# A change to a kernel

A Trainium2 kernel in Tile. Each change is traced through the code before it is run; then its result is given, and at the end why.

## The inputs

From the reference program:

~~~python
D_MODEL = 1024
BATCH = 1
SEQ = 1024
DEPTH = 1
CHUNK = 64
N_MEM = 256
HEAD_DIM = 64
D_MIX = D_MODEL
FOX_HEADS = D_MIX // 2 // HEAD_DIM
CHK_HEADS = D_MIX // 2 // HEAD_DIM
D_FOX = FOX_HEADS * HEAD_DIM
D_CHK = CHK_HEADS * HEAD_DIM
LEFT_CHUNKS = 8
BAND = (LEFT_CHUNKS + 1) * CHUNK
MAX_REL = 128
N_REL = 2 * MAX_REL + 1
Q_BLOCK = 128
MEM_HEADS = 4
MEM_HEAD_DIM = D_MODEL // MEM_HEADS
D_FF = 4 * D_MODEL
EPS = 1e-6
D_IN = 3 * D_FOX + FOX_HEADS + 3 * D_CHK
kernel_name = 'hybrid_fox_chunkrel_memxattn_block'
_drawn_inputs = setup_inputs
def setup_inputs(seed: int = 0) -> dict:
    key = jax.random.key(seed)
    ks = jax.random.split(key, 24)
    f32 = jnp.float32
    def w(k, shape, fan_in):
        return jax.random.normal(k, shape, f32) * fan_in ** -0.5
    def gain(k, n):
        return 1.0 + 0.05 * jax.random.normal(k, (DEPTH, n), f32)
    return {
        'x': jax.random.normal(ks[0], (BATCH, SEQ, D_MODEL), f32),
        'mem': jax.random.normal(ks[1], (BATCH, N_MEM, D_MODEL), f32),
        'w_in': w(ks[2], (DEPTH, D_MODEL, D_IN), D_MODEL),
        'b_fgt': 3.0 + 0.1 * jax.random.normal(ks[3], (DEPTH, FOX_HEADS), f32),
        'rel_bias': 0.2 * jax.random.normal(ks[4], (DEPTH, CHK_HEADS, N_REL), f32),
        'g_fox_out': gain(ks[5], D_FOX),
        'g_chk_out': gain(ks[6], D_CHK),
        'w_out': w(ks[7], (DEPTH, D_MIX, D_MODEL), D_MIX),
        'g_mix_pre': gain(ks[8], D_MODEL),
        'g_mix_post': gain(ks[9], D_MODEL),
        'g_mem_kv': gain(ks[10], D_MODEL),
        'w_mq': w(ks[11], (DEPTH, D_MODEL, D_MODEL), D_MODEL),
        'w_mk': w(ks[12], (DEPTH, D_MODEL, D_MODEL), D_MODEL),
        'w_mv': w(ks[13], (DEPTH, D_MODEL, D_MODEL), D_MODEL),
        'w_mo': w(ks[14], (DEPTH, D_MODEL, D_MODEL), D_MODEL),
        'g_mem_pre': gain(ks[15], D_MODEL),
        'g_mem_post': gain(ks[16], D_MODEL),
        'w_ff1': w(ks[17], (DEPTH, D_MODEL, D_FF), D_MODEL),
        'w_ff2': w(ks[18], (DEPTH, D_FF, D_MODEL), D_FF),
        'g_ff_pre': gain(ks[19], D_MODEL),
        'g_ff_post': gain(ks[20], D_MODEL),
    }
def setup_inputs(seed=0):
    import zlib
    import numpy as np
    out = dict(_drawn_inputs(seed))
    spreads = {}
    factors = {}
    for name, (base, spread) in spreads.items():
        noise = np.random.default_rng([zlib.crc32(name.encode()), seed]).standard_normal(out[name].shape)
        drawn = base * np.exp(spread * noise) if base else spread * noise
        out[name] = __import__('jax').numpy.asarray(drawn.astype(out[name].dtype))
    for name, factor in factors.items():
        out[name] = (out[name] * factor).astype(out[name].dtype)
    return out
~~~

## The kernel

This version passes the check below. Parts that the changes do not touch are left out, as marked.

~~~python
import math
from contextlib import ExitStack
import concourse.bass as bass
import concourse.tile as tile
from concourse import mybir
from concourse.masks import make_identity
F32 = mybir.dt.float32
F32R = mybir.dt.float32r
BF16 = mybir.dt.bfloat16
AF = mybir.ActivationFunctionType
ALU = mybir.AluOpType
PSUM = bass.MemoryType.PSUM
DRAM = bass.MemoryType.DRAM
P = 128
S = 1024
D = 1024
KC = D // P
TB = S // P
HT = 512
# ... lines 20 to 25 left out
class Tokens:
    def __init__(self, flow, n):
        self.flow, self.free = flow, [0.0] * n
    def ready(self, n=1):
        return len(self.free) >= n and sorted(self.free)[n - 1] <= self.flow.now
# ... lines 31 to 35 left out
class Flow:
    def __init__(self):
        self.now = self.end = 0.0
        self.free = dict.fromkeys(("V", "S", "G", "D"), 0.0)
        self.waiting = {e: [] for e in self.free}
# ... lines 41 to 43 left out
    def put(self, eng, at, cost, call, then=None, level=0):
        self.count += 1
        self.waiting[eng].append((level, at, self.count, cost, call, then))
    def load(self, at, call, then=None, took=4.5):
        self.put("D", at, 0.55, call, then and (lambda end: then(end + took)))
    def chain(self, at, parts, then=None, level=2):
        if not parts:
            return then and then(at)
        eng, cost, call = parts[0]
        more = lambda end: self.chain(end + (2.5 if eng == "D" else 0.05), parts[1:], then, level)
        self.put(eng, at, cost, call, more, level)
# ... lines 55 to 72 left out
        self.now = t
    def run(self, streams, more=lambda: False):
# ... lines 75 to 91 left out
        last = self.now
        self.upto(math.inf)
        self.now = last
# ... lines 95 to 99 left out
def build(ctx, tc, nc, out, t):
    def pool(name, bufs=1, space=None, stack=ctx, **kw):
        if space is not None:
            kw["space"] = space
        return stack.enter_context(tc.tile_pool(name=name, bufs=bufs, reuse_waits="tile", **kw))
# ... lines 105 to 107 left out
    up = pool("u4")
    psp = pool("ps", space=PSUM)
    dr = pool("dr", space=DRAM)
# ... lines 111 to 117 stand in the diff
            m = KC // self.per
            self.h = [u4(f"{name}_hi{i}", (P, self.per, n)) for i in range(m)]
            self.l = [u4(f"{name}_lo{i}", (P, self.per, n)) for i in range(m)]
        def hi(self, kc, cs=slice(None)):
            return self.h[kc // self.per][:, kc % self.per, cs]
        def lo(self, kc, cs=slice(None)):
            return self.l[kc // self.per][:, kc % self.per, cs]
    def mm3(ps, lh, ll, rh, rl, start, stop, more=False):
        nc.tensor.matmul(ps, lh, rh, start=start, stop=False, skip_group_check=more)
        nc.tensor.matmul(ps, lh, rl, start=False, stop=False, skip_group_check=more)
        nc.tensor.matmul(ps, ll, rh, start=False, stop=stop, skip_group_check=more)
    def rstd_of(ss, name):
        r = small.tile([P, 1], F32, tag="rstd", bufs=8, name=name)
        if ss.shape[1] > 1:
            nc.vector.tensor_reduce(r, ss, axis=mybir.AxisListType.X, op=ALU.add)
            ss = r
        nc.gpsimd.tensor_scalar(r, ss, EPS, None, op0=ALU.add)
# ... lines 135 to 142 left out
    ones = const.tile([P, P], F32, name="ones")
    nc.vector.memset(ones, 1.0)
    bfgt = const.tile([P, 8], F32, name="bfgt")
# ... lines 146 to 152 stand in the diff
    rd = dr.tile([8, 768], F32, name="rd")
    md = [dr.tile([P, D], F32, name=f"md{b}") for b in range(2)]
    cd = dr.tile([8, S], F32, name="cd")
    p1s = ExitStack()
    p1 = pool("p1", stack=p1s)
    def gain(p, src, name, tag="gbc"):
        g = p.tile([P, D], F32, tag=tag, bufs=2, name=name)
        nc.sync.dma_start(g, src.to_broadcast([P, D]))
        return g
    rows = []
    def bias_rows(part):
        if part == 0:
            rows.extend(p1.tile([8, 768], F32, tag="sp", bufs=5, name=k) for k in ("rrow", "rsrc"))
# ... lines 166 to 170 left out
        nc.vector.tensor_copy(rrow[:, 0:511], rrow[:, 511:512].to_broadcast([8, 511]))
    fcol = p1.tile([P, TB, 8], F32, tag="fcol", name="fcol")
    ORDER = tuple((kind, pr) for kind in "fc" for pr in range(4))
# ... lines 174 to 180 stand in the diff
        return all(flow.past(seen.get(k, math.inf)) for k in keys)
    def mark(key):
# ... lines 183 to 188 left out
    class Stock:
        def __init__(self):
            self.blocks = []
            for n, (kind, pr) in enumerate(ORDER):
# ... lines 193 to 195 left out
                self.blocks.append((("q", n), t["w_qk"][b], [P, KC, P]))
                if n > 3:
                    self.blocks.append((("v", n), t["w_v"][n - 4], [P, KC, P]))
# ... lines 199 to 225 left out
        def load(self, n=1):
            for _ in range(n):
                key, src, shape = self.to_load.pop(0)
                raw = wp.tile(shape, F32, tag="wraw", bufs=3, name="wraw" + "_".join(map(str, key)))
                nc.sync.dma_start(raw, src)
                self.raw[key] = raw
                self.to_split.append(key)
        def hi(self, key):
            raw, nm = self.raw[key], "_".join(map(str, key))
            home, shape = self.home.get(key, "w"), list(raw.shape)
# ... lines 236 to 243 left out
        def lo(self, key, eng, half=None):
# ... lines 245 to 258 left out
        def done(self, key):
# ... lines 260 to 262 left out
        def pump(self):
# ... lines 264 to 278 left out
            while self.to_split and there(("raw", self.to_split[0])):
# ... lines 280 to 282 left out
                if not free[home].ready(n):
# ... lines 284 to 286 left out
                self.to_split.pop(0)
                vec = key[0] not in "qkv" and (key[0] != "mk" or key[1] % 2)
                self.turned += 1
                def halves(at, key=key, eng="V" if vec else "G"):
                    e = nc.vector if eng == "V" else nc.gpsimd
                    last = lambda end: (seen.__setitem__(key, end), free["raw"].give(end))
                    if eng == "V":
                        flow.put(eng, at, 1.22, lambda: self.lo(key, e), last, 1)
                    else:
                        flow.put(eng, at, 1.3, lambda: self.lo(key, e, 0), lambda end: flow.put(
                            eng, end, 1.3, lambda: self.lo(key, e, 1), last, 2), 2)
# ... lines 298 to 304 stand in the diff
        parts = [
            rows_,
            lambda: vec.tensor_scalar(l, z, -1.0, None, op0=ALU.mult),
            lambda: vec.tensor_tensor(l, l, z, op=ALU.min),
            lambda: act.activation(e, l, AF.Exp),
            lambda: vec.tensor_scalar(u, e, 1.0, None, op0=ALU.add),
            lambda: act.activation(l, u, AF.Ln),
            lambda: vec.scalar_tensor_tensor(e, u, 1.0, e, op0=ALU.subtract, op1=ALU.subtract),
            lambda: act.activation(u, l, AF.Exp, scale=-1.0),
            lambda: vec.tensor_tensor(e, e, u, op=ALU.mult),
            lambda: vec.tensor_sub(e, e, l),
            lambda: vec.scalar_tensor_tensor(e, z, 0.0, e, op0=ALU.min, op1=ALU.add)]
        trs_ = []
        def turn(g):
            tr = mm_tile([8, 4, P], f"ftr{g}", "tr")
            for j in range(4):
                nc.tensor.transpose(tr[:, j, :], e[:, g * 4 + j, :], ident)
            trs_.append(tr)
# ... lines 323 to 330 stand in the diff
    groups = lambda n: (3, 2, 1, 0) if ORDER[n][0] == "f" else range(4)
    units = [(n, a, g) for n, a in heads for g in groups(n)]
    class Biases:
        def __init__(self):
            self.left = list(heads)
        def pump(self):
            while self.left and free["bias"].ready():
                n, a = self.left[0]
                kind, pr = ORDER[n]
                if kind == "f" and not there("gates"):
                    break
                self.left.pop(0)
                free["bias"].take()
                h = pr * 2 + a
                def load(n=n, a=a, kind=kind, h=h):
                    bt = bias[n, a] = p1.tile([P, S], F32, tag="bias", bufs=2, name=f"bias{kind}{h}")
                    if kind == "f":
                        nc.sync.dma_start(bt, cd[h:h + 1, :].to_broadcast([P, S]))
                    else:
                        row = rd[h:h + 1, :]
                        nc.sync.dma_start(bt[:, 0:640], bass.AP(tensor=row.tensor, offset=row.offset,
                                                                ap=[[1, P], [1, 640]]))
# ... lines 353 to 368 left out
    def score_steps():
        ready = {}
# ... lines 371 to 373 left out
        for n, a in heads:
            kind, pr = ORDER[n]
            h = pr * 2 + a
            for g in groups(n):
                probs[n, a, g] = {}
                for q in (1, 0) if kind == "f" else (0, 1):
                    i = 2 * g + q
                    nm = f"{kind}{h}g{g}{i}"
                    b0 = block_range(kind, i)
                    nk = (i + 1 - b0) * P
                    k0, boff = b0 * P, 0 if kind == "f" else 640 - nk
# ... lines 385 to 388 left out
                    for j, (o, w) in enumerate(pieces):
                        wide = max(w, 256)
                        last = j == len(pieces) - 1
# ... lines 392 to 397 left out
                            tile_ = p1.tile([P, S], F32, tag="sp", bufs=5, name=f"sp{nm}")
                        sp = tile_ if g > 1 else tile_[:, q * HT:(q + 1) * HT]
# ... lines 400 to 437 left out
    def key_steps(n, g):
        kind = ORDER[n][0]
        lo = [block_range(kind, i) for i in (2 * g, 2 * g + 1)]
        kbs = list(range(lo[0], 2 * g + 2))
        out = []
        for c in range(0, len(kbs), 2):
            slots = [(j, q) for j in range(2) for q in range(2)]
            outside = lambda: [m for m, (j, q) in enumerate(slots) if not lo[q] <= kbs[c + j] <= 2 * g + q]
# ... lines 446 to 449 left out
    def turn_steps():
        for n, a, g in units:
            for c, (kbs, slots, dead) in enumerate(key_steps(n, g)):
                yield (0.109 * (4 - len(dead)),
                       lambda: there(("p", n, a, g, 0), ("p", n, a, g, 1)) and free["tr"].ready() and free["p"].ready())
                free["tr"].take()
                free["p"].take()
                nm = f"{n}{a}{g}{c}"
# ... lines 458 to 465 stand in the diff
                        k = kbs[j] - b0
                        nc.tensor.transpose(tr[:, m, :], sp[:, k * P:(k + 1) * P], ident)
                def split(at, ph=ph, pl=pl, tr=tr, live=live, whole=whole):
                    def done(end):
                        whole(end)
                        free["tr"].give(end)
                    flow.put("V", at, 0.56 if dead else 0.7, lambda: nc.vector.tensor_sub(pl[:, live, :], tr[:, live, :],
# ... lines 473 to 479 stand in the diff
        landed = [all_of(("od", k), 32) for k in range(2)]
        for n, a, g in units:
            kind, pr = ORDER[n]
            h = pr * 2 + a
# ... lines 484 to 498 stand in the diff
                    else:
                        v = vs2[n][kb // 4][:, kb % 4, a, :]
# ... lines 501 to 523 stand in the diff
                    free["u4"].give(flow.end)
    def all_of(key, m, then=None):
        count = [m, 0.0]
        def one(at):
            count[0] -= 1
            count[1] = max(count[1], at)
            if count[0] == 0:
                seen[key] = count[1]
                if then:
                    then(count[1])
        return one
    def project_steps(what, n, part, ths=(0, 1)):
        kind, pr = ORDER[n]
        u = 3 if what == "v" else 2
        for th in ths:
            cs = slice(th * HT, (th + 1) * HT)
            for kc in range(KC):
# ... lines 541 to 566 left out
                    kl[n, a] = p1.tile([P, S], F32R, tag="klo", bufs=4, name=f"kl{n}{a}")
            both = []
            for a, (own, oth) in enumerate(HALVES):
                def last(at, both=both):
# ... lines 571 to 573 left out
                if what == "q":
                    pv = ps.rearrange("p (a b) -> p a b", b=P)[:, :, ::1 if kind == "f" else -1]
                    dst = qs[n, a].rearrange("p (a b) -> p a b", b=P)[:, th * 4:th * 4 + 4, :]
                    hi = lambda dst=dst, pv=pv, own=own: nc.scalar.activation(dst[own], pv[own], AF.Copy, scale=-0.125)
                    lo = lambda dst=dst, pv=pv, own=own, oth=oth: nc.vector.scalar_tensor_tensor(
                        dst[oth], pv[own], -0.125, f(dst[own]), op0=ALU.mult, op1=ALU.subtract)
                    flow.put("S", flow.end, 0.6, hi, lambda at, lo=lo, last=last: flow.put(
                        "V", at, 0.7, lo, lambda end: (last(end), part(end)), 1), 1)
                else:
                    d, l = kd[n, a], kl[n, a]
                    hi = lambda d=d, ps=ps, own=own, cs=cs: nc.scalar.activation(d[own, cs], ps[own], AF.Copy)
                    lo = lambda d=d, l=l, ps=ps, own=own, cs=cs: nc.vector.tensor_sub(l[own, cs], ps[own], f(d[own, cs]))
                    copy = lambda x, own=own, oth=oth, cs=cs: nc.sync.dma_start(f(x[oth, cs]), f(x[own, cs]))
                    def then(at, lo=lo, last=last, copy=copy, d=d, l=l):
                        flow.load(at, lambda: copy(d), part, 2.3)
                        flow.put("V", at, 0.7, lo, lambda end: (last(end), flow.load(
                            end, lambda: copy(l), part, 2.3)), 1)
                    flow.put("S", flow.end, 0.6, hi, then, 1)
        if 1 in ths:
# ... lines 593 to 599 stand in the diff
            turn(g)
# ... lines 601 to 607 stand in the diff
            for th in range(2):
                yield 0.436, lambda: there(("vt", n, th)) and free["tr"].ready()
                free["tr"].take()
                tr = mm_tile([P, 4, P], f"vtr{n}{th}", "tr")
                for b in range(4):
                    nc.tensor.transpose(tr[:, b, :], vt[n][:, th * HT + b * P:th * HT + (b + 1) * P], ident)
                src = tr.rearrange("p b (a d) -> p b a d", d=64)
                dst = vs2[n][th]
                def lo(at, src=src, dst=dst, key=("v", n, th)):
                    flow.put("V", at, 0.7, lambda: nc.vector.tensor_sub(
                        dst[:, :, :, 64:128], src, f(dst[:, :, :, 0:64])),
                        lambda end: (free["tr"].give(end), seen.__setitem__(key, end)), 1)
                flow.put("S", flow.end, 0.6, lambda src=src, dst=dst: nc.scalar.activation(
                    dst[:, :, :, 0:64], src, AF.Copy), lo, 1)
# ... lines 622 to 624 left out
        for k in range(0, KC, 2):
# ... lines 626 to 630 left out
            tr = mm_tile([P, 2, 2, P], f"tr_mem{k}", "tr")
# ... lines 632 to 634 left out
            src = tr.rearrange("p a q b -> p a (q b)")
            i, o = k // mT.per, k % mT.per
            dh, dl = mT.h[i][:, o:o + 2, :], mT.l[i][:, o:o + 2, :]
            def lo(at, src=src, dh=dh, dl=dl, k=k):
                flow.put("V", at, 0.7, lambda: nc.vector.tensor_sub(dl, src, f(dh)),
                         lambda end: (free["tr"].give(end), seen.__setitem__(("mT", k), end)), 1)
            flow.put("S", flow.end, 0.6, lambda src=src, dh=dh: nc.scalar.activation(dh, src, AF.Copy), lo, 1)
        for _ in range(2):
            free["raw"].give(flow.end)
    def mem_norm():
        g = raw_tile("g_mem_kv")
        nc.sync.dma_start(g, t["g_mem_kv"].to_broadcast([P, D]))
        for b in range(2):
# ... lines 648 to 651 left out
                junk = p1.tile([P, D], BF16, tag="ph", bufs=2, name=f"junkm{b}")
# ... lines 653 to 657 left out
            store = lambda xt=xt, b=b: nc.sync.dma_start(md[b], xt)
# ... lines 659 to 685 left out
                     lambda at, nb=nb, ps=ps: flow.put("V", at, 0.43, lambda: nc.vector.tensor_sub(
                         km.lo(nb), ps, f(km.hi(nb))), free["mm"].give, 1), 1)
        keep.append(km)
    def memory_value_steps(keep):
        mT = mem_in[2]
        vh, vl = [], []
        for nh, bank in enumerate(("mm", "s")):
            cs = slice(nh * HT, (nh + 1) * HT)
            ps = []
            for kp in range(4):
                for m in range(2):
# ... lines 697 to 709 left out
                    for j in range(2):
                        kc = kp * 2 + j
                        mm3(ps[m], mT.hi(kc, ms), mT.lo(kc, ms), wh[:, j, :], wl[:, j, :], kc == 0, kc == KC - 1)
                    if kp == 3:
                        flow.put("S", flow.end, 0.6, lambda m=m, p=ps[m], cs=cs: nc.scalar.activation(vh[m][:, cs], p, AF.Copy),
                                 lambda at, m=m, p=ps[m], cs=cs, bank=bank: flow.put("V", at, 0.7, lambda: nc.vector.tensor_sub(
                                     vl[m][:, cs], p, f(vh[m][:, cs])), free[bank].give, 1), 1)
                stock.done(("mv", nh, kp))
        for _ in range(4):
# ... lines 719 to 722 left out
    class Outputs:
        def __init__(self):
            self.left = [(th, g) for g in range(2) for th in range(2)]
        def pump(self):
            while self.left:
                th, g = self.left[0]
# ... lines 729 to 735 stand in the diff
            yh = [u4(f"yT_hi{th}{g}{i}", (P, 2, HT)) for i in range(2)]
# ... lines 737 to 744 stand in the diff
                adds = [lambda o=o: nc.vector.tensor_add(sq, sq, o) for o in
# ... lines 746 to 752 stand in the diff
            for i in range(2):
                for j in range(2):
# ... lines 755 to 772 stand in the diff
            yield 0.5, lambda: there(("sq", th, g)) and free["pv"].ready()
            free["pv"].take()
            sq = parts[th, g][2]
            rs = parts["rs", th, g] = small.tile([P, 4], F32, tag="rs4", bufs=4, name=f"rs{th}{g}")
            ps = mm_tile([P, 4], f"ssh{th}{g}", "pv")
# ... lines 778 to 780 left out
            def add(rs=rs, ps=ps):
                nc.vector.tensor_scalar(rs, ps, EPS, None, op0=ALU.add)
            def root(at, rs=rs, key=("rs", th, g)):
                free["pv"].give(at)
                flow.put("G", at, 1.1, lambda: nc.gpsimd.tensor_tensor(rs, rs, mhalf[:, 0:4], op=ALU.pow), mark(key))
            flow.put("V", flow.end, 0.16, add, root)
# ... lines 787 to 798 left out
        for _ in range(4):
# ... lines 800 to 802 left out
    class Rows:
        def __init__(self):
            self.left = [("w", n) for n in range(TB)] + [("m", n) for n in range(4)]
        def pump(self):
            while self.left and free["xt"].ready():
                nm, n = self.left[0]
# ... lines 809 to 812 left out
                def load(nm=nm, n=n):
                    xin[nm, n] = p2.tile([P, D], F32, tag="xt", bufs=2, name=f"xt{nm}{n}")
                    nc.sync.dma_start(xin[nm, n], t["x"][n * P:(n + 1) * P, :] if nm == "w" else x1d[n])
                flow.load(flow.now, load, mark(("xt", nm, n)))
    def close_row(nm, n, at, dst, gnext, then):
# ... lines 818 to 822 left out
        def add():
            x = xin[nm, n]
            nc.vector.scalar_tensor_tensor(x, y, r[0], x, op0=ALU.mult, op1=ALU.add)
        def store(end):
# ... lines 827 to 829 left out
                    ("V", 1.3, lambda: nc.vector.scalar_tensor_tensor(y, xin[nm, n], r[1], gains[gnext],
                                                                      op0=ALU.mult, op1=ALU.mult))]
            flow.chain(end, rest, lambda t_: (free["xt"].give(t_), then(t_)), 1)
        def wait(end):
            if ("xt", nm, n) in seen:
                flow.put("V", max(end, seen["xt", nm, n]), 1.3, add, store, 1)
            else:
                flow.put("G", end + 0.5, 0.0, lambda: None, wait)
        flow.put("G", at, 0.95, lambda: root(0, ss[:, 0:1], ss[:, 1:2]), wait, 1)
    stored = [all_of(("yd", th), 8) for th in range(2)]
    class Back:
        def __init__(self):
            self.left = [0, 1]
        def pump(self):
            while self.left and there(("yd", self.left[0])) and free["u4"].ready(6) and (
# ... lines 845 to 847 left out
                done = all_of(("yb", th), 4)
                for b in range(4):
                    flow.load(flow.now, lambda b=b, th=th: nc.sync.dma_start(ys["w", th][0][b], yd[th * 4 + b]), done)
    def y_half(name):
        return p1.tile([P, HT], F32R, tag="klo", bufs=4, name=name)
    def mix_steps(g):
        for th, nh in ((0, 0), (0, 1), (1, 0), (1, 1)):
# ... lines 855 to 885 left out
                                  ("V", 0.7, lambda: nc.vector.tensor_tensor(yc, yc, gains["mix"][:, cs], op=ALU.mult))]
# ... lines 887 to 901 left out
    def row_steps(nm, th, dst, name):
        for a in (0, 2):
            for k in range(0, KC, 2):
# ... lines 905 to 917 left out
                src = tr.rearrange("p a q b -> p a (q b)")
# ... lines 919 to 922 left out
                    flow.put("V", at, 0.7, lambda: nc.vector.tensor_sub(dl, src, f(dh)),
                             lambda end: (free[bk].give(end), seen.__setitem__(key, end)))
                flow.put("S", flow.end, 0.6, lambda src=src, dh=dh: nc.scalar.activation(dh, src, AF.Copy), lo)
        for _ in range(4):
# ... lines 927 to 947 left out
                             "V", at, 0.7, lambda: nc.vector.scalar_tensor_tensor(
                                 b, ps, 0.0625, f(a), op0=ALU.mult, op1=ALU.subtract),
                             lambda end: (free["mm"].give(end), seen.__setitem__(key, end))))
        for _ in range(8):
            free["u4"].give(flow.end)
    def memory_score_steps():
        for th in range(2):
# ... lines 955 to 981 left out
        for th in range(2):
# ... lines 983 to 990 left out
                    tr = mm_tile([P, 2, 2, P], f"mtr{th}{h}{b2}", "tr")
# ... lines 992 to 998 left out
                                 "V", at, 0.7, lambda: nc.vector.tensor_sub(dl, tr, f(dh)),
                                 lambda end: (free["tr"].give(end), seen.__setitem__(key, end))))
    def memory_out_steps():
        for th in range(2):
# ... lines 1003 to 1012 left out
                    ps = mm_tile([P, HT], f"mo{th}{h}{nb}", "pv")
# ... lines 1014 to 1020 left out
                                 "V", at, 0.7, lambda: nc.vector.tensor_sub(ol, ps, f(oh)),
                                 lambda end: (free["pv"].give(end), done(end))))
                free["pt"].give(flow.end)
        for _ in range(8):
            free["u4"].give(flow.end)
    def product_steps(th, nhs):
        for nh in nhs:
# ... lines 1028 to 1030 left out
            for kp, b in first + [(kp, b) for kp in (2, 3) for b in range(4)]:
# ... lines 1032 to 1041 left out
                oh, ol = outs[th, kp]
# ... lines 1043 to 1046 left out
                if kp == 3:
                    y, ss = (x[b] for x in ys["m", th])
                    both = []
# ... lines 1050 to 1055 left out
                    flow.put("V", flow.end, 0.7, lambda y=y, p=ps[b], cs=cs: nc.vector.tensor_tensor(
                        y[:, cs], p, gains["memo"][:, cs], op=ALU.mult), left)
# ... lines 1058 to 1079 left out
        for _ in range(16):
# ... lines 1081 to 1098 left out
    with tc.manual_schedule():
# ... lines 1100 to 1103 left out
        def load_xt(th, kp, cut=False):
# ... lines 1105 to 1108 left out
        def load_wv(g, i, cut=False):
            a, b = WV[g][i]
            shape = [P, b - a, 264 if g == 0 else 256]
# ... lines 1112 to 1120 left out
                r = p1.tile([P, D], F32, tag="bias" if b % 4 else "sp", bufs=2 if b % 4 else 5, name=f"x_{b}")
            nc.sync.dma_start(r, t["x"][b * P:(b + 1) * P, :])
            xrow.append(r)
        for _ in zip(load_xt(0, 0, True), load_wv(0, 0, True)):
# ... lines 1125 to 1137 left out
        def wv_split(g, i, eng, cut=False):
# ... lines 1139 to 1148 left out
            both = [(w[0][:, j, :], w[1][:, j, :]) for j in range(n)]
            return (both, lambda: part(slice(1, n))) if cut else both
        hT = [Act(f"hT{h}") for h in range(2)]
        def plain_split(th, kc):
            x, g = xf[th][kc // 2][:, kc % 2, :], gp[:, kc:kc + 1]
            h, l = hT[th].hi(kc), hT[th].lo(kc)
            nc.scalar.activation(h, x, AF.Copy, scale=g)
            nc.vector.scalar_tensor_tensor(l, x, g, f(h), op0=ALU.mult, op1=ALU.subtract)
        ssx = [small.tile([P, 4], F32, tag="ss4", bufs=2, name=f"ss4{th}") for th in range(2)]
        def square(b):
            junk = p1.tile([P, D], BF16, tag="ph", bufs=2, name=f"junk{b}")
            nc.scalar.activation(junk, xrow[b], AF.Square, scale=1.0 / 32.0, accum_out=ssx[b // 4][:, b % 4:b % 4 + 1])
        rt = []
        def root(th):
            r = rall[:, th * 4:th * 4 + 4]
            nc.gpsimd.tensor_scalar(r, ssx[th], EPS, None, op0=ALU.add)
            nc.gpsimd.tensor_tensor(r, r, mhalf[:, 0:4], op=ALU.pow)
            d = p1.tile([P, 4, P], F32, tag="ph", bufs=2, name=f"diag{th}")
            for b in range(4):
                nc.vector.tensor_scalar(d[:, b, :], ident, r[:, b:b + 1], 1.0, op0=ALU.mult, op1=ALU.mult)
            return d
# ... lines 1170 to 1176 stand in the diff
            x = xf[th][kc // 2][:, kc % 2, :]
            nc.vector.scalar_tensor_tensor(x, x, gp[:, kc:kc + 1], rt[th], op0=ALU.mult, op1=ALU.mult)
        def norm_split(th, kc):
            x = xf[th][kc // 2][:, kc % 2, :]
            h, l = hT[th].hi(kc), hT[th].lo(kc)
            nc.scalar.activation(h, x, AF.Copy)
            nc.vector.tensor_sub(l, x, f(h))
        def value_banks(g, th):
            tags = (("mm", "s"), ("tr", "pv"))[g]
            n = 264 if g == 0 else 256
            return [mm_tile([P, n], f"v{g}{th}{b}", tags[b // 2]) for b in range(4)]
        def value_part(banks, th, w, kcs):
            for kc in kcs:
                for b in range(4):
                    c = slice(b * P, (b + 1) * P)
                    mm3(banks[b], hT[th].hi(kc, c), hT[th].lo(kc, c), *w[kc], kc == 0, kc == KC - 1)
        def values_out(g, th, banks):
            for b in range(4):
                kb = th * 4 + b
                r = rall[:, kb:kb + 1]
                src = banks[b][:, 0:256].rearrange("p (h d) -> p h d", d=64)
                dh = vs[g][kb // 2][:, kb % 2, :, 0:64]
# ... lines 1199 to 1203 left out
        w0, rest = wv_split(0, 0, nc.vector, True)
        plain_split(0, 0)
        rest()
        for kc in range(1, 3):
            plain_split(0, kc)
        w0 += wv_split(0, 1, nc.vector)
        for kc in range(3, 6):
            plain_split(0, kc)
        w0 += wv_split(0, 2, nc.vector)
        for kc in range(6, 8):
            plain_split(0, kc)
        V = value_banks(0, 0)
# ... lines 1216 to 1228 left out
        values_out(0, 0, V)
        spread(0, d, "s")
        value_part(W, 0, w1, range(5, 8))
        for kc in range(4):
            plain_split(1, kc)
        V = value_banks(0, 1)
        value_part(V, 1, w0, range(4))
        for kc in range(4, 8):
            plain_split(1, kc)
        value_part(V, 1, w0, range(4, 5))
        for b in range(4, 6):
            square(b)
        for kc in range(2):
            norm(0, kc)
        values_out(1, 0, W)
        for b in range(6, 8):
            square(b)
# ... lines 1246 to 1253 stand in the diff
            norm_split(0, kc)
        W = value_banks(1, 1)
        value_part(W, 1, w1, range(KC))
        gparts, gate_turn, gate_scan, gate_store = forget_gates()
        values_out(0, 1, V)
# ... lines 1259 to 1261 left out
        for kc in range(3):
# ... lines 1263 to 1265 left out
        for kc in range(3, 6):
# ... lines 1267 to 1269 left out
        for kc in range(6, KC):
            norm(1, kc)
        for kc in range(2):
# ... lines 1273 to 1275 left out
        for kc in range(2, KC):
# ... lines 1277 to 1281 left out
        flow.free.update(V=5.0, S=3.0)
# ... lines 1283 to 1290 left out
        for key, src in (("mix", "g_mix_post"), ("mem", "g_mem_pre")):
            gains[key] = gain(p2, t[src], src)
        flow.pumps[1] = Rows().pump
# ... lines 1294 to 1318 left out
        def __init__(self, name, tiles=None):
# ... lines 1320 to 1326 left out
        raw = wp.tile([P, D], F32, tag="wraw", bufs=3, name=name)
        nc.sync.dma_start(raw, src)
        return raw
    class HiLo:
# ... lines 1331 to 1338 left out
        def both(self, eng):
# ... lines 1340 to 1342 left out
    def product(ps, w, off, blk, more=False):
        for kc in range(4):
# ... lines 1345 to 1352 left out
    def put(j, i, c):
        nc.sync.dma_start(gd[i][j // 2][:, j % 2, :], c)
    def first_row(j, wa, tags=(None, None)):
# ... lines 1356 to 1359 left out
        p1 = t2(f"p1_{j}")
# ... lines 1361 to 1364 left out
    def split_ahead(j, raw, apart=False):
# ... lines 1366 to 1371 left out
    def ahead(j):
        _, p1, g11, add = first_row(j, was.pop(j), ("mm", "s"))
# ... lines 1374 to 1396 left out
                tr = mm_tile([P, 2, 2, P], f"trx{a}{kp}", ("tr", "pv")[self.i])
# ... lines 1398 to 1428 left out
        def low(self, n=4):
# ... lines 1430 to 1454 left out
        ps = mm_tile([P, HT], f"ym11{b}", "tr" if b < 2 else "pv")
# ... lines 1456 to 1467 left out
    add = {}
# ... lines 1469 to 1471 left out
    add[0] = ahead(0)
# ... lines 1473 to 1478 left out
    add[1] = ahead(1)
# ... lines 1480 to 1486 left out
    add[2] = ahead(2)
# ... lines 1488 to 1491 left out
    k0, k1 = slice(0, HT), slice(HT, D)
# ... lines 1493 to 1497 left out
        def load(self, k, apart=False):
            if apart:
                self.raw[k] = u4(f"wfu{self.j}", (P, D), F32)
                nc.sync.dma_start(self.raw[k], t["w_ff1"][self.j + k * NP].rearrange("p a b -> p (a b)"))
            else:
                self.raw[k] = ff1_raw(self.j + k * NP)
        def sums(self, eng=nc.gpsimd):
# ... lines 1505 to 1510 left out
        def sum4(self, eng=nc.gpsimd):
# ... lines 1512 to 1525 left out
    add[3] = ahead(3)
# ... lines 1527 to 1531 left out
    add[4] = ahead(4)
# ... lines 1533 to 1540 left out
        both = u4(f"p1r{j}", (P, 2, HT), F32)
# ... lines 1542 to 1544 left out
    add[5] = ahead(5)
# ... lines 1546 to 1548 left out
    add[6] = ahead(6)
# ... lines 1550 to 1560 left out
    NK = NP // 2
    W11, W12, W21, W22 = range(4)
    order = ((0, "B11"), (1, "B21"), (4, "T2"), (3, "T1"), (5, "T3"), (6, "B22"), (2, "T4"))
    steps = [(n, k) for n in range(7) for k in range(NK)]
# ... lines 1565 to 1609 left out
    with manual:
# ... lines 1611 to 1725 left out
        def half(b, n):
# ... lines 1727 to 1797 left out
def _layout(i):
# ... lines 1799 to 1810 left out
    return {
# ... lines 1812 to 1820 left out
        "g_heads": a(np.concatenate([i["g_fox_out"][0], i["g_chk_out"][0]]).reshape(KC, P).T),
# ... lines 1822 to 1828 left out
        "g_pre": a(i["g_mix_pre"][0].reshape(KC, P).T),
        **{k: i[k] for k in ("g_mix_post", "g_mem_kv", "g_mem_pre", "g_mem_post",
                             "g_ff_pre", "g_ff_post")},
    }
def kernel(**inputs):
# ... lines 1834 to 1840 stand in the diff
        layer(tc, out, t)
    r = run_bass_kernel_spmd(nc, [{f"in_{n}": v for n, v in arrays.items()}], core_ids=[0])
    return r.results[0]["out_y"].reshape(1, S, D)
~~~

## The check

Each version is built for the chip and then run in the instruction-level simulator with its race detector on. The run must end, and the outputs must be finite and agree with the reference within bounds. A version can fail by a data race, a semaphore race, a deadlock, NaN or inf, wrong values, a read of memory that it has not written, or a refusal by the build. The simulator fills memory that was never written with NaN and refuses most reads of bytes that still belong to an earlier tile. Tile gives a tile its slot at its first write; tiles of one tag take their slots in the order in which the code first writes them, while other ready work may be reordered; a deadlock over slots is found when the kernel is built.

## Change 1, to the kernel above

~~~diff
--- before.py
+++ after.py
@@ -111,7 +111,7 @@
     def mm_tile(shape, name, tag="mm"):
         return psp.tile(shape, F32, tag=tag, bufs=2, name=name)
     def u4(name, shape, dt=F32R):
-        return up.tile(list(shape), dt, tag="u4", bufs=34, name=name)
+        return up.tile(list(shape), dt, tag="u4", bufs=32, name=name)
     class Act:
         def __init__(self, name, n=HT):
             self.per = 1024 // n
@@ -146,7 +146,7 @@
     gcol = const.tile([P, KC], F32, name="gcol")
     gp = const.tile([P, KC], F32, name="gp")
     rall = const.tile([P, TB], F32, name="rall")
-    od = [[[dr.tile([P, HT], F32, name=f"od{k}_{h}{m}") for m in "hl"] for h in range(2)] for k in range(KC)]
+    od = [[dr.tile([3, P, HT], F32, name=f"od{k}_{h}") for h in range(2)] for k in range(KC)]
     yd = [dr.tile([P, D], F32, name=f"yd{b}") for b in range(TB)]
     x1d = [dr.tile([P, D], F32, name=f"x1d{b}") for b in range(TB)]
     x2d = [dr.tile([P, D], F32, name=f"x2d{b}") for b in range(TB)]
@@ -174,7 +174,7 @@
     HALVES = [(slice(a * 64, a * 64 + 64), slice(64 - a * 64, 128 - a * 64)) for a in range(2)]
     flow = Flow()
     free = {k: Tokens(flow, n) for k, n in
-            dict(s=2, tr=2, pv=2, mm=2, sp=5, p=2, klo=4, bias=2, raw=2, w=2, ot=3, u4=6,
+            dict(s=2, tr=2, pv=2, mm=2, sp=5, p=2, klo=4, bias=2, raw=2, w=2, ot=3, u4=8,
                  q=4, mp=4, pt=1, xt=2, wq=0).items()}
     seen = {}
     def there(*keys):
@@ -298,7 +298,7 @@
                 flow.put("S", flow.now, 1.06, lambda key=key: self.hi(key), halves, 2)
     def forget_gates():
         z, e, l, u = [p1.tile([P, TB, 8], F32, tag="fg", bufs=4, name=f"f{n}") for n in "zelu"]
-        ea, la, ua = [p1.tile([8, S], F32, tag="klo", bufs=4, name=f"f{n}a") for n in "elu"]
+        ea, la = [p1.tile([8, S], F32, tag="bias", bufs=2, name=f"f{n}a") for n in "el"]
         vec, act = nc.vector, nc.scalar
         calls = [lambda b=b: vec.tensor_add(z[:, b, :], fcol[:, b, :], bfgt) for b in range(TB)]
         rows_ = lambda: [calls.pop(0)() for _ in range(TB)]
@@ -323,8 +323,7 @@
         def out(g):
             act.activation(ea[:, g * HT:(g + 1) * HT], trs_[g].rearrange("p a b -> p (a b)"), AF.Copy)
         def scan():
-            vec.memset(ua, 0.0)
-            vec.tensor_tensor_scan(la, ea, ua, 0.0, op0=ALU.add, op1=ALU.add)
+            vec.tensor_tensor_scan(la, ea, ea, 0.0, op0=ALU.add, op1=ALU.min)
         return parts, (turn, out), scan, lambda: nc.sync.dma_start(cd, la)
     bias, qs, kd, kl, vs2, probs, trs, pvs = {}, {}, {}, {}, {}, {}, {}, {}
     heads = [(n, a) for n in range(8) for a in range(2)]
@@ -458,8 +457,8 @@
                 live = slice(1 if dead == [0] else 0, 3 if dead == [3] else 4)
                 whole = mark(("t", n, a, g, c))
                 tr = mm_tile([P, 4, P], f"ptr{nm}", "tr")
-                ph = p1.tile([P, 4, P], F32R, tag="ph", bufs=2, name=f"ph{nm}")
-                pl = p1.tile([P, 4, P], F32R, tag="pl", bufs=2, name=f"pl{nm}")
+                both = p1.tile([P, 2, 4, P], F32R, tag="ph", bufs=2, name=f"p{nm}")
+                ph, pl = both[:, 0], both[:, 1]
                 for m, (j, q) in enumerate(slots):
                     if m not in dead:
                         sp, b0, i = probs[n, a, g][q]
@@ -473,7 +472,7 @@
                                                                         f(ph[:, live, :])), done)
                 flow.put("S", flow.end, 0.49 if dead else 0.6, lambda ph=ph, tr=tr, live=live: nc.scalar.activation(
                     ph[:, live, :], tr[:, live, :], AF.Copy), split)
-                trs[n, a, g, c] = ph, pl
+                trs[n, a, g, c] = both
             for _ in range(1 + (g > 1)):
                 free["sp"].give(flow.end)
     def value_steps():
@@ -484,15 +483,14 @@
             kcol = pr if kind == "f" else 4 + pr
             steps = key_steps(n, g)
             for c, (kbs, slots, dead) in enumerate(steps):
-                yield (0.48, lambda: there(("t", n, a, g, c), ("v", n, 0), ("v", n, 1))
+                yield (0.35 if dead else 0.46, lambda: there(("t", n, a, g, c), ("v", n, 0), ("v", n, 1))
                        and (c or free["pv"].ready() and free["ot"].ready()))
                 if c == 0:
                     free["pv"].take()
-                    pv = mm_tile([P, 2, P], f"pv{n}{a}{g}", "pv")
-                ph, pl = trs.pop((n, a, g, c))
+                    pv = mm_tile([P, 2, 2 * P], f"pv{n}{a}{g}", "pv")
+                x = trs.pop((n, a, g, c))
                 full = 1 if dead == [0] else 0
-                todo = [(full, ph), (1 - full, ph), (1 - full, pl), (full, pl)]
-                for m, (half, x) in enumerate(todo):
+                for m, half in enumerate((full, 1 - full)):
                     kb = kbs[slots[2 * half][0]]
                     if n < 4:
                         v = vs[pr // 2][kb // 2][:, kb % 2, (pr % 2) * 2 + a, :]
@@ -501,23 +499,24 @@
                     qs_ = [k for k in (2 * half, 2 * half + 1) if k not in dead]
                     k0, k1 = qs_[0], qs_[-1] + 1
                     q0 = slots[k0][1]
-                    nc.tensor.matmul(pv[:, q0:q0 + k1 - k0, :], v, x[:, k0:k1, :], start=c == 0 and m == 0,
-                                     stop=c + 1 == len(steps) and m == 3, skip_group_check=True)
+                    nc.tensor.matmul(pv[:, :, q0 * P:(q0 + k1 - k0) * P], v, x[:, :, k0:k1, :].rearrange("p m k q -> p m (k q)"),
+                                     start=c == 0 and m == 0, stop=c + 1 == len(steps) and m == 1, skip_group_check=True)
                 free["p"].give(flow.end)
             def leave(pv=pv, kind=kind, nm=f"{n}{a}{g}", a=a, kcol=kcol, g=g, step=1 if kind == "f" else -1):
                 box = {}
                 def copy():
-                    box["t"] = p1.tile([P, 2, P], F32, tag="ot", bufs=3, name=f"ot{nm}")
-                    nc.scalar.activation(box["t"][:, :, ::step], pv, AF.Copy)
+                    box["t"] = p1.tile([P, 2, 2, P], F32, tag="ot", bufs=3, name=f"ot{nm}")
+                    nc.scalar.activation(box["t"][:, :, :, ::step], pv.rearrange("p m (k q) -> p m k q", q=P), AF.Copy)
                 def store(at):
                     free["pv"].give(at)
                     done = all_of(("ot", nm), 2, lambda end: (free["ot"].give(end), landed["fc".index(kind)](end)))
-                    for m in range(2):
-                        flow.load(at, lambda m=m: nc.sync.dma_start(
-                            od[kcol][g // 2][m][a * 64:a * 64 + 64, (g % 2) * 256:(g % 2) * 256 + 256],
-                            box["t"][m * 64:m * 64 + 64].rearrange("p a b -> p (a b)")), done, 2.2)
+                    o = od[kcol][g // 2][:, a * 64:a * 64 + 64, (g % 2) * 256:(g % 2) * 256 + 256]
+                    flow.load(at, lambda: nc.sync.dma_start(
+                        o[0:2].rearrange("m p c -> p m c"), box["t"][0:64].rearrange("p m k q -> p m (k q)")), done, 2.2)
+                    flow.load(at, lambda: nc.sync.dma_start(
+                        o[2], box["t"][64:128, 0].rearrange("p k q -> p (k q)")), done, 2.2)
                 free["ot"].take()
-                flow.put("S", flow.end, 0.4, copy, store)
+                flow.put("S", flow.end, 0.6, copy, store)
             leave()
             if g == groups(n)[3] and a == 1:
                 for _ in range({1: 4, 3: 4}.get(n, 2 if n > 3 else 0)):
@@ -593,7 +592,7 @@
             stock.done((what, n))
     vt = {}
     def side_steps():
-        yield 0.87, lambda: flow.now > 5.0 and free["tr"].ready(2)
+        yield 0.87, lambda: flow.now > 13.0 and free["tr"].ready(2)
         turn, out = gate_turn
         for g in range(2):
             free["tr"].take()
@@ -601,7 +600,7 @@
         def turned(at):
             for _ in range(2):
                 free["tr"].give(at)
-            flow.chain(at, [("V", 3.2, gate_scan), ("D", 0.55, gate_store)],
+            flow.chain(at, [("V", 2.4, gate_scan), ("D", 0.55, gate_store)],
                        lambda at: seen.__setitem__("gates", at + 2.0), -1)
         flow.chain(flow.end, [("S", 0.6, lambda: out(0)), ("S", 0.6, lambda: out(1))], turned, -1)
         for n in range(4, 8):
@@ -729,7 +728,7 @@
                 if not (there(("od", g)) and ((th, g) == (0, 0) or there("keys")) and free["u4"].ready(12 if (th, g) == (0, 0) else 9)):
                     break
                 self.left.pop(0)
-                for _ in range(9):
+                for _ in range(7):
                     free["u4"].take()
                 self.one(th, g)
         def one(self, th, g):
@@ -737,8 +736,6 @@
             yl = [u4(f"yT_lo{th}{g}{i}", (P, 2, HT)) for i in range(2)]
             sq = u4(f"sq{th}{g}", (P, HT), F32)
             os = [u4(f"oin{th}{g}{i}", (P, 2, HT), F32) for i in range(2)]
-            ol = [u4(f"oil{th}{g}{i}", (P, 2, HT), F32) for i in range(2)]
-            eng, add_cost, adder = ("G", 1.45, nc.gpsimd) if g == 0 else ("V", 0.7, nc.vector)
             parts[th, g] = yh, yl, sq
             split = all_of(("y", th, g), 4)
             def summed(at):
@@ -746,7 +743,7 @@
                         (os[0][:, 1, :], os[1][:, 0, :], os[1][:, 1, :])]
                 def done(end):
                     seen["sq", th, g] = end
-                    for _ in range(4):
+                    for _ in range(2):
                         free["u4"].give(end)
                 flow.chain(at, [("V", 0.7, call) for call in adds], done, 1)
             squared = all_of(("squares", th, g), 4, summed)
@@ -755,18 +752,19 @@
                     kc = g * 4 + i * 2 + j
                     gc, o, dh, dl = gcol[:, kc:kc + 1], os[i][:, j, :], yh[i][:, j, :], yl[i][:, j, :]
                     dst = sq if kc % 4 == 0 else o
-                    low = ol[i][:, j, :]
-                    def loaded(at, gc=gc, o=o, dh=dh, dl=dl, dst=dst, low=low, last=i == 1 and j == 1):
+                    def loaded(at, gc=gc, o=o, dh=dh, dl=dl, dst=dst):
                         flow.chain(at, [
-                            (eng, add_cost, lambda: adder.tensor_add(o, o, low)),
                             ("S", 0.63, lambda: nc.scalar.activation(dh, o, AF.Copy, scale=gc)),
                             ("V", 0.75, lambda: nc.vector.scalar_tensor_tensor(
                                 dl, o, gc, f(dh), op0=ALU.mult, op1=ALU.subtract))],
                             lambda end: (split(end), flow.put("S", end, 0.63, lambda: nc.scalar.activation(
                                 dst, o, AF.Square), squared, 1)), 1)
-                    here = all_of(("oin", th, kc), 2, loaded)
-                    for m, x in enumerate((o, low)):
-                        flow.load(flow.now, lambda x=x, kc=kc, m=m: nc.sync.dma_start(x, od[kc][th][m]), here, 3.0)
+                    def add(at, m=1, o=o, src=od[kc][th], loaded=loaded):
+                        if m == 3:
+                            return loaded(at)
+                        flow.put("G", at, 0.9, lambda: nc.gpsimd.dma_start(o, src[m], accum_op=ALU.add),
+                                 lambda end: add(end + 4.5, m + 1, o, src, loaded), 1)
+                    flow.load(flow.now, lambda o=o, src=od[kc][th]: nc.sync.dma_start(o, src[0]), add, 3.0)
     outputs = Outputs()
     def rstd_steps(g, ths=(0, 1)):
         for th in ths:
@@ -1170,7 +1168,7 @@
         def spread(th, d, tag):
             ps = mm_tile([P, HT], f"rt{th}", tag)
             nc.tensor.matmul(ps, ones, d.rearrange("p a b -> p (a b)"), start=True, stop=True)
-            r = p1.tile([P, HT], F32, tag="pl", bufs=2, name=f"rt{th}")
+            r = p1.tile([P, HT], F32, tag="ot", bufs=3, name=f"rt{th}")
             nc.scalar.activation(r, ps, AF.Copy)
             rt.append(r)
         def norm(th, kc):
@@ -1246,8 +1244,8 @@
         for kc in range(2, 6):
             norm(0, kc)
         d = root(1)
+        value_part(V, 1, w0, range(5, 8))
         spread(1, d, "pv")
-        value_part(V, 1, w0, range(5, 8))
         for kc in range(6, KC):
             norm(0, kc)
         for kc in range(KC):
@@ -1834,7 +1832,7 @@
     import concourse.bacc as bacc
     from concourse.bass_utils import run_bass_kernel_spmd
     arrays = _layout(inputs)
-    nc = bacc.Bacc("TRN2", target_bir_lowering=False, num_devices=1, dynamic_dma_scratch_size=256)
+    nc = bacc.Bacc("TRN2", target_bir_lowering=False, num_devices=1, dynamic_dma_scratch_size=4096)
     t = {n: nc.dram_tensor(f"in_{n}", v.shape, F32, kind="ExternalInput").ap() for n, v in arrays.items()}
     out = nc.dram_tensor("out_y", (S, D), F32, kind="ExternalOutput").ap()
     with tile.TileContext(nc, schedule_with_timeline_sim=True) as tc:
~~~

### Trace

1. Hunks in order.
- `u4` bufs 34→32.
- `od` becomes 16 DRAM tiles of [3, P, HT].
- Token count `u4` 6→8.
- `ea`, `la` move from tag `klo` to tag `bias`; `ua` goes.
- The scan reads `ea` twice, with op1 `min`.
- `ph` and `pl` become one tile `both` in tag `ph`.
- The PV product uses a full PSUM bank [P, 2, 256], with two matmuls per step.
- `ot` doubles; its stores write three planes.
- The gate turn starts after 13.0.
- `Outputs` takes 7 tokens, gives back 2, and sums by accumulating GpSimd DMAs.
- `rt` moves from tag `pl` to tag `ot`.
- `spread(1, d, "pv")` moves behind one `value_part`.
- DMA scratch 256→4096.

2. Space per partition. A `u4` slot is (P, 2, HT) in 4-byte elements, 4096 bytes, so two fewer give -8192. Tag `ph` goes from 2×2048 to 2×4096 and tag `pl` loses 2×2048, net 0. Tag `ot` goes from 3×1024 to 3×2048, +3072; `rt` at 512×4 = 2048 fits that slot. Scratch adds 3840 if it is counted per partition. The sum is -1280 bytes. An unprinted user of `pl` would alter this, but no printed line has one left. The space does not grow.

3. `u4` tokens: does 8 overclaim on 32 slots? `hT` is two `Act` objects with per = 2, so 4 hi + 4 lo each, 16 slots. The value releases give 4 at n = 1 and 4 at n = 3, which fits `vs[g][kb // 2]` with 4 tiles per group, 8 slots. 16 + 8 = 24, and 32 - 24 = 8. The old 6 on 34 was 4 below the same difference. If some unprinted tile were held at the start, 8 would overclaim; the printed lines show none. Whether the later feed-forward phase fits in 32 slots is decided in left-out lines. This stays as residual risk of a slot deadlock.

4. `Outputs` count. New tiles: `yh` 2, `yl` 2, `sq` 1, `os` 2, which is 7 and matches `range(7)`. After the sums only the two `os` tiles die, matching `range(2)`; the remaining 5 are the same as 9 - 4 before. The ready thresholds 12 and 9 exceed 7. Balanced.

5. The scan. Is `(ea + state) min ea` the running sum? State starts at 0. First trip: `ea0 + 0`, min with `ea0`, gives `ea0`. Next: state ≤ 0, so `ea1 + state ≤ ea1`, also after rounding, and min returns the sum. This needs `ea ≤ 0`; it holds log-sigmoid, `min(z,0)` minus a positive log. With bias 3 and unit-scale logits, exp(-|z|) is far above rounding size, so no positive value arises. The last column follows the same rule. Both inputs are one SBUF tile starting at partition 0, so the two-quadrant hazard in the Trainium skill's VectorE page does not apply. No reader of `ua` remains in the printed code.

6. `ea`, `la` in tag `bias`, two slots. Earlier users are the rows `x_1,2,5,6`, last read by `square(6)` before `forget_gates` is called. Later users are `bt` tiles. `heads[0]` is kind "f", and `if kind == "f" and not there("gates"): break` stops every bias load until the store of `la` has been issued. `ea` is read by the scan, `la` by the store, both earlier in emission. The slot waits therefore point backward, with no cycle. Size 1024×4 equals the slot. Closed.

7. Does `flow.now > 13.0` starve anything? A q projection is 2 halves × 24 matmuls of about 0.22, roughly 10 units, and k the same, so tensor work carries time past 13 before pair 0 is complete, without needing gates. The `run` loop is left out. A stall is not indicated.

8. The split tile. `ph, pl = both[:, 0], both[:, 1]` are [P, 4, P] each. The activation writes `ph[:, live]` and the subtraction writes `pl[:, live]`. The matmul reads `x[:, :, k0:k1, :]`, with k only from non-dead slots. Dead = [3]: half 0 reads slots 0-1, half 1 reads slot 2 only; live is 0:3. Dead = [0]: half 1 reads 2-3, half 0 reads 1; live is 1:4. No unwritten byte is read. `whole` is set after the VectorE part, and Tile tracks both writers. The (k q) merge is legal: q has step 1 and k has step 128.

9. PSUM. `pv` is 2×256×4 = 2048 bytes, one bank, two slots in tag `pv`. The full half gives a moving size of 2×2×128 = 512, at the limit. The first matmul, c = 0 and m = 0, is the full half and covers all 512 columns, so later ones with start=False add. A half with one slot writes columns q0·128..+128 in both planes, size 256, shape [P, 2, 128] on both sides. `stop` is at m == 1, the last of two. The whole bank belongs to one group, so no second start clears it. Good.

10. Terms. Rows 0-63 hold v_hi and rows 64-127 hold v_lo. Plane m = 0 is ph, plane 1 is pl. Stored: hi·ph and hi·pl in `o[0:2]`, lo·ph in `o[2]`. The dropped lo·pl is second order. Shapes: `o[0:2]` rearranged is [64, 2, 256] against `box["t"][0:64]` [64, 2, 256]; `o[2]` is [64, 256] against `[64:128, 0]` [64, 256]. Are three free dimensions legal on ScalarE? The existing write to `dst[:, :, :, 0:64]` has three, and the SBUF page of the Trainium skill gives operands a 4-D layout. Reversal by `::step` acts within each 128 as before. The copy fills every element that is stored.

11. Coverage of `od`. Head a writes rows a·64..+64, g writes columns (g%2)·256 in half g//2, and all three planes are written. 8 heads × 4 g = 32 calls to `landed` still match `all_of(..., 32)`, and `all_of(("ot", nm), 2)` gets exactly two loads.

12. Accumulating loads. First `o <- src[0]` on the sync queue, then `add` with m = 1, then 2, and at m = 3 `loaded`. Is `add` late bound across the four trips? Yes, but `o, src, loaded` are passed on explicitly, so a later trip's function runs with the right arguments. The Trainium skill's DMA page demands a completion wait between accumulates to the same bytes and allows accumulate only from GpSimd. All three write the same tile slice, so Tile's dependencies insert semaphore waits, and the issuer is `nc.gpsimd`. Dtypes are F32 on both sides. Each DMA has 128 rows of 2048 bytes, modest beside the 4096-byte scratch. The activation that reads `o` is emitted after m = 2. Order holds.

13. `rt` in `ot`: two tiles in three slots, read by `norm` before the flow starts; `ot` tiles come later. The moved `spread(1)` reads diagonal `d`, made before it, and takes a `pv` bank after `values_out(1, 0, W)` and before `value_banks(1, 1)`; `rt[1]` is first read by `norm(1, ...)`, later. No allocation order in `pv` changes.

14. Weighing. No printed line produces a fault. The riskiest new access is the accumulate chain into `o`, closed by the `add(end + 4.5, m + 1, ...)` sequence on one Tile-tracked tile. The main uncertainty is slot pressure of 32 `u4` buffers in unprinted phases, which would appear as a deadlock at build. The forecast is a pass.

Verdict before the run: it passes the check (chance of passing: 75 in 100).

### Result

The version passed the check. It also gave the right result on a Trainium2 chip.

## Why change 1 passed

A near version deadlocked:

~~~text
DeadlockException: Deadlock detected!
Tile qs01_871 (needed by I-890, InstActivation from kernel.py::576) is waiting for a slot of tag 'u4' of pool 'u4' (bufs=29); all of that tag's slots are held by hT0_hi0_182, hT0_hi1_183, hT0_hi2_184, hT0_hi3_185, hT0_lo0_186, hT0_lo1_187, hT0_lo2_188, hT0_lo3_189, hT1_hi0_190, hT1_hi1_191, hT1_hi2_192, hT1_hi3_193, hT1_lo0_194, hT1_lo1_195, hT1_lo2_196, hT1_lo3_197, qs00_870, vs0_0_174, vs0_1_175, vs0_2_176, vs0_3_177, vs1_0_178, vs1_1_179, vs1_2_180, vs1_3_181, whik_0_786, whiq_0_781, wlok_0_787, wloq_0_782.
[cut]
~~~

From that version to this one:

~~~diff
--- before.py
+++ after.py
@@ -112,5 +112,5 @@
         return psp.tile(shape, F32, tag=tag, bufs=2, name=name)
     def u4(name, shape, dt=F32R):
-        return up.tile(list(shape), dt, tag="u4", bufs=29, name=name)
+        return up.tile(list(shape), dt, tag="u4", bufs=32, name=name)
     class Act:
         def __init__(self, name, n=HT):
@@ -175,5 +175,5 @@
     flow = Flow()
     free = {k: Tokens(flow, n) for k, n in
-            dict(s=2, tr=2, pv=2, mm=2, sp=5, p=2, klo=4, bias=2, raw=2, w=2, ot=3, u4=6,
+            dict(s=2, tr=2, pv=2, mm=2, sp=5, p=2, klo=4, bias=2, raw=2, w=2, ot=3, u4=8,
                  q=4, mp=4, pt=1, xt=2, wq=0).items()}
     seen = {}
@@ -484,5 +484,5 @@
             steps = key_steps(n, g)
             for c, (kbs, slots, dead) in enumerate(steps):
-                yield (0.46, lambda: there(("t", n, a, g, c), ("v", n, 0), ("v", n, 1))
+                yield (0.35 if dead else 0.46, lambda: there(("t", n, a, g, c), ("v", n, 0), ("v", n, 1))
                        and (c or free["pv"].ready() and free["ot"].ready()))
                 if c == 0:
@@ -507,5 +507,5 @@
                 def copy():
                     box["t"] = p1.tile([P, 2, 2, P], F32, tag="ot", bufs=3, name=f"ot{nm}")
-                    nc.scalar.activation(box["t"][:, :, ::step, :], pv.rearrange("p m (k q) -> p m k q", q=P), AF.Copy)
+                    nc.scalar.activation(box["t"][:, :, :, ::step], pv.rearrange("p m (k q) -> p m k q", q=P), AF.Copy)
                 def store(at):
                     free["pv"].give(at)
@@ -1833,5 +1833,5 @@
     from concourse.bass_utils import run_bass_kernel_spmd
     arrays = _layout(inputs)
-    nc = bacc.Bacc("TRN2", target_bir_lowering=False, num_devices=1, dynamic_dma_scratch_size=16384)
+    nc = bacc.Bacc("TRN2", target_bir_lowering=False, num_devices=1, dynamic_dma_scratch_size=4096)
     t = {n: nc.dram_tensor(f"in_{n}", v.shape, F32, kind="ExternalInput").ap() for n, v in arrays.items()}
     out = nc.dram_tensor("out_y", (S, D), F32, kind="ExternalOutput").ap()
~~~

The easiest place to break is the slot count of tag `u4`. The near version had `bufs=29` and the build stopped with all 29 held: 16 `hT` tiles, 8 `vs` tiles, 4 weight halves (`whiq_0`, `wloq_0`, `whik_0`, `wlok_0`) and `qs00`. `qs01` was the thirtieth request.

With 24 slots held by `hT` and `vs`, 29 leaves 5, while the schedule was told `u4=6`. The six tiles wanted at that point, four weight halves and two `qs`, do not fit.

This version has `bufs=32` and `u4=8`: 32 - 24 = 8, so that demand leaves two slots over. The starting kernel had 34 - 24 = 10 behind 6 tokens.

The rule comes from the message and the code: tiles simultaneously needed must not exceed `bufs`, and the token count steers emission only; it creates no slot. How the `q`, `w` and `u4` tokens share the slots is in left-out lines. The 29 buffers with the rest of this version unchanged: not run.

The pass in the simulator and the right result on the chip are separate facts; both hold here.

The trace in hindsight. The forecast was right. Step 3 decided it: 16 + 8 = 24 and 32 - 24 = 8; the near version's message bears out the 24 held slots, not the token budget itself. Step 3 left the feed-forward phase, and step 7 the `run` loop, to unprinted lines; the pass settles both for this build. Step 14 looked for `u4` pressure in unprinted phases, a guess; the near version stopped already at `qs01`, in the first pair's projections. The pass also settles the doubt about space. Steps 8 to 12 closed the split tile, the bank, the three planes and the accumulate chain from printed lines.

To carry over. When a change lowers a tag's `bufs` and edits the token budget that paces its use, list the tiles held across the busiest early phase, subtract them from `bufs`, and compare the remainder both with the budget and with the tiles the next step must hold together.
